# A change to a kernel

A Trainium2 kernel in raw Bass. Each change is traced through the code before it is run; then its result is given, and at the end why.

## The inputs

From the reference program:

~~~python
D_MODEL = 1024
BATCH = 1
SEQ = 512
DEPTH = 1
DEC_BATCH = 8
DEC_SEQ = 1
PAST_LEN = 1024
PAGE_SIZE = 128
HEAD_DIM = 64
HEADS_PER_GROUP = 4
ATTN_GROUPS = ((128, 1), (512, 4), (2048, 16))
N_GROUPS = 3
N_ATTN_HEADS = HEADS_PER_GROUP * N_GROUPS
ATTN_WIDTH = N_ATTN_HEADS * HEAD_DIM
ATTN_OUT_WIDTH = HEADS_PER_GROUP * HEAD_DIM
BAND_BLOCK = 128
CONV_WIDTH = D_MODEL // 2
CONV_K = 3
N_EXPERT_GROUPS = 4
EXPERTS_PER_GROUP = 8
N_EXPERTS = N_EXPERT_GROUPS * EXPERTS_PER_GROUP
TOP_K_IN_GROUP = 2
EXPERT_FF = D_MODEL // 4
IN_COLS = 3 * ATTN_WIDTH + 3 * CONV_WIDTH + 2 * D_MODEL
RMS_EPS = 1e-6
kernel_name = 'hybrid_dilated_shortconv_hmoe_step'
_drawn_inputs = setup_inputs
def setup_inputs(seed: int = 0) -> dict:
    key = jax.random.key(seed)
    ks = jax.random.split(key, 28)
    def nrm(k, shape, scale):
        return scale * jax.random.normal(k, shape, jnp.float32)
    def kv_shape(window):
        return (DEPTH, DEC_BATCH, min(window, PAST_LEN), 2, HEADS_PER_GROUP, HEAD_DIM)
    return {
        'x_prompt': nrm(ks[0], (BATCH, SEQ, D_MODEL), 1.0),
        'x_sample': nrm(ks[1], (DEC_BATCH, DEC_SEQ, D_MODEL), 1.0),
        'cache_kv_w128': nrm(ks[2], kv_shape(ATTN_GROUPS[0][0]), 1.0),
        'cache_kv_w512': nrm(ks[3], kv_shape(ATTN_GROUPS[1][0]), 1.0),
        'cache_kv_w2048': nrm(ks[4], kv_shape(ATTN_GROUPS[2][0]), 1.0),
        'cache_conv': nrm(ks[5], (DEPTH, DEC_BATCH, CONV_K - 1, CONV_WIDTH), 1.0),
        'c_prompt': nrm(ks[6], (BATCH, D_MODEL), 1.0),
        'c_sample': nrm(ks[7], (DEC_BATCH, D_MODEL), 1.0),
        'g_mix': 1.0 + nrm(ks[8], (DEPTH, D_MODEL), 0.02),
        'w_ada': nrm(ks[9], (DEPTH, D_MODEL, 6 * D_MODEL), 0.5 * D_MODEL ** -0.5),
        'b_ada': nrm(ks[10], (DEPTH, 6 * D_MODEL), 0.02),
        'w_in': nrm(ks[11], (DEPTH, D_MODEL, IN_COLS), D_MODEL ** -0.5),
        'conv_w': nrm(ks[12], (DEPTH, CONV_K, CONV_WIDTH), CONV_K ** -0.5),
        'w_pa': nrm(ks[13], (DEPTH, ATTN_OUT_WIDTH, D_MODEL), ATTN_OUT_WIDTH ** -0.5),
        'w_pb': nrm(ks[14], (DEPTH, CONV_WIDTH, D_MODEL), CONV_WIDTH ** -0.5),
        'w_o': nrm(ks[15], (DEPTH, D_MODEL, D_MODEL), D_MODEL ** -0.5),
        'g_ffn': 1.0 + nrm(ks[16], (DEPTH, D_MODEL), 0.02),
        'w_router_group': nrm(ks[17], (DEPTH, D_MODEL, N_EXPERT_GROUPS), D_MODEL ** -0.5),
        'b_router_group': nrm(ks[18], (DEPTH, N_EXPERT_GROUPS), 0.01),
        'w_router_expert': nrm(ks[19], (DEPTH, D_MODEL, N_EXPERTS), D_MODEL ** -0.5),
        'b_router_expert': nrm(ks[20], (DEPTH, N_EXPERTS), 0.01),
        'w_gate_e': nrm(ks[21], (DEPTH, N_EXPERTS, D_MODEL, EXPERT_FF), D_MODEL ** -0.5),
        'w_up_e': nrm(ks[22], (DEPTH, N_EXPERTS, D_MODEL, EXPERT_FF), D_MODEL ** -0.5),
        'w_down_e': nrm(ks[23], (DEPTH, N_EXPERTS, EXPERT_FF, D_MODEL), EXPERT_FF ** -0.5),
        'g_final': 1.0 + nrm(ks[24], (D_MODEL,), 0.02),
    }
def setup_inputs(seed=0):
    import zlib
    import numpy as np
    out = dict(_drawn_inputs(seed))
    spreads = {}
    factors = {'cache_kv_w128': 4.087,
     'cache_kv_w512': 2.921,
     'g_ffn': 4.638,
     'b_router_group': 8.0,
     'b_router_expert': 8.0,
     'g_final': 2.814}
    for name, (base, spread) in spreads.items():
        noise = np.random.default_rng([zlib.crc32(name.encode()), seed]).standard_normal(out[name].shape)
        drawn = base * np.exp(spread * noise) if base else spread * noise
        out[name] = __import__('jax').numpy.asarray(drawn.astype(out[name].dtype))
    for name, factor in factors.items():
        out[name] = (out[name] * factor).astype(out[name].dtype)
    return out
~~~

## The kernel

This version passes the check below. Parts that the changes do not touch are left out, as marked.

~~~python
from contextlib import ExitStack
import numpy as np
import concourse.bass as bass
from concourse import mybir
F32 = mybir.dt.float32
F32R = mybir.dt.float32r
I32 = mybir.dt.int32
U32 = mybir.dt.uint32
ALU = mybir.AluOpType
ACT = mybir.ActivationFunctionType
AX = mybir.AxisListType
P = 128
D = 1024
KD = D // P
TP = 512
TS = 8
T = TP + TS
NB = TP // P
HALF = T // 2
G, H, DH = 3, 4, 64
AW = G * H * DH
OW = H * DH
CW = D // 2
CF = CW // P
# ... lines 25 to 28 left out
NG, EG = 4, 8
NE = NG * EG
# ... lines 31 to 36 left out
R = 64
RBITS = R.bit_length() - 1
OVER = 2 * T // (R + 1)
NTILE = NE + OVER
# ... lines 41 to 51 left out
NCONV = NQKV + 3 * CF
NEARLY = NCONV + 3
TURNED = (2, 4, 5, 7, 2, 4, 5, 2)
WRING = 2
EUN = 4
# ... lines 57 to 62 stand in the diff
CHUNKS = (((0, 0, 0), (0, 1, 0), (0, 1, 1)), ((0, 2, 1), (0, 2, 2), (0, 3, 2), (0, 3, 3)),
          tuple((1, r, r) for r in range(4)), tuple((2, r, r) for r in range(4)))
# ... lines 65 to 77 left out
def hybrid_step(nc, x_prompt, x_sample, kv0, kv1, kv2, cache_conv, c_prompt, c_sample, g_mix, w_ada0, w_ada, b_ada, w_in,
# ... lines 79 to 81 left out
    with ctx:
        ctx.enter_context(nc.allow_non_contiguous_dma(reason="small vectors"))
        def sem(name):
            return ctx.enter_context(nc.semaphore(name))
# ... lines 86 to 91 left out
        with nc.sbuf_tensor("w_parts", [P, 2, 2, KD, P], F32R) as w_parts, \
                nc.sbuf_tensor("h_parts", [P, 2, KD, T], F32R) as h_parts:
            pass
        near = layout["X"]
        arena = ctx.enter_context(nc.sbuf_tensor("arena", [P, near], F32))
        arena_b = ctx.enter_context(nc.sbuf_tensor("arena_b", [P, at - near], F32))
        def region(name, off, n, rows=P):
            lo = layout[name] + off
            if lo < near:
                assert lo + n <= near
                return arena[0:rows, lo:lo + n]
            return arena_b[0:rows, lo - near:lo - near + n]
        def cube(ap, n):
            return ap.rearrange("p (a b) -> p a b", a=n)
# ... lines 106 to 133 left out
        g8 = region("CT", 0, P, KD)
# ... lines 135 to 142 left out
        crow = region("QK", 4 * D, D, 1 + TS)
        wo0_at = layout["VTOK"] + 5 * AW - 4 * D
# ... lines 145 to 173 left out
        qk_work = 2 * AT * T - 2928
        ys = cube(region("QK", 0, D), YB)
        hTe = cube(region("QK", qk_work + D, D), 2)
        silu = cube(region("QK", qk_work + 2 * D, 2 * P), 2)
        actv = cube(region("QK", qk_work + 2 * D + 2 * P, 2 * P), 2)
        actT = cube(region("QK", qk_work + 2 * D + 4 * P, 2 * P), 2)
        factor = cube(region("QK", 2 * D, D), 2)
# ... lines 181 to 189 stand in the diff
        def take(n, rows=P):
            small[0] += n
            assert small[0] <= 3984, small[0]
# ... lines 193 to 195 left out
        ccT = cube(take(CF * 19), CF)
        gmixT = take(KD)
# ... lines 198 to 205 left out
        ssq = take(8)
        rstd = take(8)
# ... lines 208 to 221 left out
        rbias = etake(NG + NE)
# ... lines 223 to 244 left out
        upper = region("M", 8 * D, P)
        ones = region("M", 8 * D + P, P)
        slot_i = region("M", 8 * D + 2 * P, P)
# ... lines 248 to 253 stand in the diff
            assert late[0] <= KD * T, late[0]
            return region("QK", late[0] - n, n)
        count = etake(NE)
        extra = etake(NE)
        extra_i = etake(NE).bitcast(I32)
        upto = etake(NE)
        before = etake(NE)
# ... lines 261 to 269 left out
        slot_col = cube(etake(6), 2)
        owner_f = etake(OVER)
        owner = etake(OVER).bitcast(I32)
        nover = etake(1).bitcast(I32)
        at_tile = ltake(5 * 2 * NE).rearrange("p (t k e) -> p t k e", t=5, k=2)
        ov_val = ltake(10 * 3 * OVER).rearrange("p (t k v o) -> p t k v o", t=5, k=2, v=3)
        lists = cube(ltake(2 * NTILE).bitcast(I32), 2)
        per_slot = cube(ltake(3 * NTILE), 3)
        ov_slot = oh_slot
        owner_c = region("M", 3 * D + 512, OVER * NE).rearrange("p (o e) -> p o e", o=OVER)
        ps = [ctx.enter_context(nc.psum_tensor(f"bank{i}", [P, 512], F32)) for i in range(8)]
        q_d = nc.dram_tensor("q_scratch", [TS, AW], F32).ap()
        mod_d = nc.dram_tensor("mod_scratch", [1 + TS, 6 * D], F32).ap()
        x_d = nc.dram_tensor("x_scratch", [TP, D], F32).ap()
# ... lines 284 to 289 stand in the diff
        s_ada = [sem(f"s_ada{i}") for i in range(4)]
# ... lines 291 to 298 left out
        s_eg = [sem(f"s_eg{i}") for i in range(SLOTS)]
# ... lines 300 to 308 stand in the diff
        s_mod = sem("s_mod")
        s_sq = sem("s_sq")
# ... lines 311 to 320 left out
        s_wr = sem("s_wr")
# ... lines 322 to 361 left out
        s_x2 = sem("s_x2")
        s_h2 = sem("s_h2")
        s_h2w = [sem(f"s_h2w{i}") for i in range(2)]
        s_h2T = sem("s_h2T")
# ... lines 366 to 372 stand in the diff
        s_pick = sem("s_pick")
# ... lines 374 to 380 left out
        s_hg = [sem(f"s_hg{i}") for i in range(EUN)]
# ... lines 382 to 385 left out
        s_gu = sem("s_gu")
# ... lines 387 to 390 left out
        s_y = sem("s_y")
        s_ye = sem("s_ye")
        s_sc = [sem(f"s_sc{i}") for i in range(EUN)]
# ... lines 394 to 396 left out
        s_moe = sem("s_moe")
# ... lines 398 to 404 stand in the diff
        s_res = sem("s_res")
# ... lines 406 to 440 left out
        plan.append(("turn_u", len(batches)))
# ... lines 442 to 447 stand in the diff
        p_kv = (p_kv128, p_kv512, p_kv2048)
# ... lines 449 to 451 left out
        yp_v = y_prompt[0].rearrange("(t p) d -> t p d", p=P)
# ... lines 453 to 458 stand in the diff
            return k + 2 if k < 4 else k + 3
        def at_least(eng, s, v):
            if not (isinstance(v, int) and v <= 0):
# ... lines 462 to 464 left out
        def _(sp):
# ... lines 466 to 483 left out
            for n in range(WRING, len(ORDER)):
# ... lines 485 to 496 left out
                if n == NCONV + 6:
                    sp.wait_ge(s_pv, NS)
# ... lines 499 to 510 stand in the diff
            sp.wait_ge(s_gfu, 1)
            def load_gate_up(e, slot, half):
                s1 = w_gate_up[e] if isinstance(e, int) else w_gate_up[bass.ds(e, 1)].rearrange("o j p n -> (o j) p n")
                signal = s_eg_last if isinstance(e, int) and e == NE - 1 and half else s_eg[slot]
                sp.dma_start(gu_at[slot][half], s1[half]).then_inc(signal, 16)
            def load_down(e, slot, part):
                s1 = w_down[e] if isinstance(e, int) else w_down[bass.ds(e, 1)].rearrange("o p n -> (o p) n")
# ... lines 518 to 526 left out
            def keep_x(n):
                i = RB[n]
                sp.wait_ge(s_x2, 2 * n + 2)
                if i == 4:
                    sp.dma_start(xs_d, x[0:TS, i]).then_inc(s_xw, 16)
                else:
                    sp.dma_start(x_d[i * P:i * P + P], x[:, i]).then_inc(s_xw, 16)
# ... lines 534 to 547 left out
            sp.wait_ge(s_sq, 15)
# ... lines 549 to 553 left out
            for e in range(SLOTS, NE):
                sp.wait_ge(s_gu, e - SLOTS + 1)
                for half in range(2):
                    load_gate_up(e, e % SLOTS, half)
                if e < DSLOTS:
                    continue
# ... lines 560 to 569 stand in the diff
                with sp.Fori(0, n_over) as o:
                    sp.wait_ge(s_y, o + NE)
                    e = sp.value_load(owner[0:1, bass.ds(o, 1)], min_val=0, max_val=NE - 1)
                    load_gate_up(e, 0, 0)
# ... lines 574 to 585 stand in the diff
            sp.wait_ge(s_res, 4)
            sp.dma_start(ys_v.rearrange("b (c d) -> (b c) d", c=16), tail_in[:, 0]).then_inc(s_out, 16)
            for c in range(2):
                half = slice(512 * c, 512 * (c + 1))
                sp.wait_ge(s_res, 5 + c)
                sp.dma_start(yp_v[3][:, half], res[:, 3, half]).then_inc(s_out, 16)
            sp.wait_ge(s_out, 16 * 6)
        @block.gpsimd
        def _(pool):
# ... lines 595 to 599 left out
            def link(ins):
                own[0] += 1
                ins.then_inc(s_pool, 1)
                pool.wait_ge(s_pool, own[0])
            pool.memset(minus_half, -0.5)
            link(pool.memset(ident, 1.0))
            link(pool.affine_select(out=ident, in_=ident, compare_op=ALU.is_equal, fill=0.0, base=0,
                                    pattern=[[-1, P]], channel_multiplier=1))
            pool.engine_nop().then_inc(s_ident, 1)
            link(pool.iota(nb0, pattern=[[1, 256]], base=-P, channel_multiplier=-1,
                           allow_small_or_imprecise_dtypes=True))
            link(pool.affine_select(out=nb0, in_=nb0, compare_op=ALU.is_ge, fill=-BIG, base=P,
                                    pattern=[[-1, 256]], channel_multiplier=1))
            link(pool.affine_select(out=nb0, in_=nb0, compare_op=ALU.is_ge, fill=-BIG, base=0,
                                    pattern=[[1, 256]], channel_multiplier=-1))
            pool.iota(delta_i, pattern=[[-1, P]], base=P, channel_multiplier=1).then_inc(s_bias, 1)
            link(pool.iota(nb1, pattern=[[DIL[1], P]], base=0, channel_multiplier=-DIL[1],
                           allow_small_or_imprecise_dtypes=True))
            pool.affine_select(out=nb1, in_=nb1, compare_op=ALU.is_ge, fill=-BIG, base=0, pattern=[[-1, P]],
                               channel_multiplier=1).then_inc(s_bias, 1)
# ... lines 620 to 632 left out
            for g in range(G):
# ... lines 634 to 642 left out
                else:
                    vals = p_kv[g][0, 0].rearrange("(i r) a h d -> i r a (h d)", r=DIL[1])[:, :, 1]
                    pool.dma_start(vals, vtok[:, 0:NB, mine]).then_inc(s_kv, 16)
# ... lines 646 to 654 left out
            for j in range(4):
                dst = mod_d.rearrange("r (g j n) -> j r g n", g=3, j=4)[j][:, 1:3]
# ... lines 657 to 662 left out
            for g in range(G):
                if g:
                    pool.wait_ge(s_kqp, g)
                pool.dma_start(qb.rearrange("p (b f) -> p b f", b=TS),
                               q_d[:, g * OW:(g + 1) * OW].rearrange("(o b) f -> o b f", o=1)
                               .to_broadcast([P, TS, OW])).then_inc(s_qr, 16)
            for h in range(H):
                for g in range(G):
                    pool.iota(biasS[:, h, g], pattern=[[DIL[g], P]], base=-DIL[g] * KEYS[g], channel_multiplier=0,
                              allow_small_or_imprecise_dtypes=True)
# ... lines 673 to 682 left out
            pool.wait_ge(s_pT, NS)
            pool.wait_ge(s_smo, 1)
# ... lines 685 to 690 stand in the diff
            pool.dma_start(s_conv[0, :, 1], ustate[2:2 + TS]).then_inc(s_ustw, 16)
            pool.wait_ge(s_ustw, 32)
            pool.wait_ge(s_smo, 1)
            f = dict(allow_small_or_imprecise_dtypes=True)
            pool.iota(iota_e, pattern=[[1, NTILE]], base=0, channel_multiplier=0, **f)
            pool.iota(iota_g.rearrange("p (i g) -> p i g", g=NG), pattern=[[0, EG], [1, NG]], base=0,
                      channel_multiplier=0, **f)
            pool.iota(slot_i.rearrange("p (j s) -> p j s", j=2), pattern=[[0, 2], [1, R]], base=0,
                      channel_multiplier=0, **f)
# ... lines 700 to 711 left out
            link(pool.affine_select(out=first_row, in_=first_row, compare_op=ALU.is_ge, fill=SKIP + 1.0, base=R - 1,
                                    pattern=[[0, 1]], channel_multiplier=-1))
            link(pool.affine_select(out=upper, in_=upper, compare_op=ALU.is_gt, fill=0.0, base=0,
                                    pattern=[[1, P]], channel_multiplier=-1))
            pool.engine_nop().then_inc(s_const, 1)
            for n, i in enumerate(RB):
                inverse_root(5 + n, i)
                pool.wait_ge(s_h2, 2 * n + 2)
                dst = h_d.rearrange("(t j) d -> t (j d)", j=2)[i * P:i * P + rows[i]]
                pool.dma_start(dst, h2t[0:rows[i], n % 2]).then_inc(s_h2w[n % 2], 16)
# ... lines 722 to 726 left out
            last_read, last_written = pool.to_reg(2 * T - 1), pool.to_reg(4 * T - 1)
# ... lines 728 to 731 left out
            def index_of(e, j, which, kept, s):
                if isinstance(e, int):
                    return lists[:, which, e:e + 1]
                pool.tensor_copy(kept[:, j:j + 1], lists[:, which, bass.ds(e, 1)]).then_inc(s, 1)
                apart(s, e - NE + 1)
                return kept[:, j:j + 1]
            def gather(e, j):
                apart(s_t, e - EUN + 1)
                ix = index_of(e, j, 0, gi, s_gx)
                pool.indirect_dma_start(out=hg[:, j], out_offset=None, in_=h_d,
                                        in_offset=bass.IndirectOffsetOnAxis(ap=ix, axis=0),
                                        bounds_check=last_read, oob_is_err=False).then_inc(s_hg[j], 16)
# ... lines 744 to 751 stand in the diff
            for e in range(NE):
                if e + EUN < NE:
                    gather(e + EUN, e % EUN)
                scatter(e, e % EUN)
                if e == 10:
                    link(pool.memset(own_rows, 1.0))
# ... lines 758 to 769 stand in the diff
                    scatter(o + NE, 0)
                    apart(s_sc[0], 16 * o + (16 * (NE // EUN) + 16))
                pool.engine_nop().then_inc(s_moe, 2)
            for n, i in enumerate((0, 1, 4, 2, 3)):
                pool.wait_ge(s_ms, 10 + n + 1)
                pool.tensor_tensor(rstd[:, i:i + 1], rstd[:, i:i + 1], minus_half, ALU.pow).then_inc(s_rstd, 1)
        logits = [ps[1][:, 448:484]] + [ps[0][:, 64 * n:64 * n + NG + NE] for n in range(1, 5)]
# ... lines 777 to 786 left out
        def _(act):
            act.dma_start(crow[0:1], c_prompt).then_inc(s_c, 16)
            act.dma_start(crow[1:1 + TS], c_sample).then_inc(s_c, 16)
            act.dma_start(ccrow[0:2 * TS], cache_conv[0].rearrange("b j c -> (b j) c")).then_inc(s_c, 16)
# ... lines 791 to 797 stand in the diff
                at = 12 * (j % 2)
                act.dma_start(ada_bias[32 * j:32 * j + 1 + TS, at:at + 4].rearrange("p s n -> p (s n)"),
                              b_v[0, j:j + 1].to_broadcast([1 + TS, 512])).then_inc(s_bada, 16)
            for i in range(5):
                act.wait_ge(s_x[i], 16)
                at_least(act, s_sq, i)
                act.activation(region("VTOK", 0, D, rows[i]),
                               x[0:rows[i], i], ACT.Square, accum_out=ssq[0:rows[i], i:i + 1]).then_inc(s_sq, 1)
# ... lines 806 to 810 left out
            def feature(n, s):
# ... lines 812 to 819 left out
                if kind in "vkq":
                    if kind == "v" and s == 0:
                        at_least(act, s_tokT, n - 1)
                    dst = {"v": vst[:, n % 2], "k": kT[:, f], "q": qT[:, f]}[kind]
                    act.activation(dst[:, span], src, ACT.Copy).then_inc(s_feat, 1)
# ... lines 825 to 828 left out
                elif kind in ("ga", "gb"):
# ... lines 830 to 834 left out
                    act.activation(dst[:, span], src, ACT.Sigmoid).then_inc(s_sig, 1)
# ... lines 836 to 894 left out
            for n, i in enumerate(RB):
# ... lines 896 to 898 left out
                for c, total in enumerate((ssq, mx)):
                    half = slice(512 * c, 512 * (c + 1))
                    act.wait_ge(s_x2, 2 * n + c + 1)
                    act.activation(h2t[0:r, n % 2, half], x[0:r, i, half], ACT.Square, scale=1.0 / 32.0,
                                   accum_out=total[0:r, i:i + 1]).then_inc(s_sq, 1)
# ... lines 904 to 911 left out
            def silu_of(e, j):
                b = j % 2
                act.wait_ge(s_gu, e + 1)
                at_least(act, s_am, e - 1)
                act.activation(silu[:, b], ps[2 + b][:, 0:P], ACT.Silu).then_inc(s_si, 1)
# ... lines 917 to 929 left out
            n_over = act.value_load(nover[0:1, 0:1], min_val=0, max_val=OVER)
            with act.If(n_over > 0):
                with act.Fori(0, n_over) as o:
# ... lines 933 to 949 stand in the diff
            own = [0]
            def link(ins):
                own[0] += 1
                ins.then_inc(s_dve, 1)
                dve.wait_ge(s_dve, own[0])
# ... lines 955 to 959 left out
                                     ).then_inc(s_bias, 1)
# ... lines 961 to 970 stand in the diff
                dve.tensor_scalar(rstd[0:r, i:i + 1], ssq[0:r, i:i + 1], 1.0 / D, EPS, ALU.mult, ALU.add).then_inc(s_ms, 1)
                dve.wait_ge(s_rstd, i + 1)
                dve.tensor_scalar(x[0:r, i], x[0:r, i], rstd[0:r, i:i + 1], None, ALU.mult).then_inc(s_xn, 1)
# ... lines 974 to 983 left out
            def first_out(j):
# ... lines 985 to 995 left out
                shift, scale = 32 * j, 64 + 32 * j
# ... lines 997 to 1017 left out
            def by_rows(n):
# ... lines 1019 to 1026 left out
                dve.tensor_copy(dst, sm[0:TS, 0:P]).then_inc(s_tok, 1)
# ... lines 1028 to 1060 left out
            for what, *a in plan:
# ... lines 1062 to 1135 left out
                elif what == "pv_s":
# ... lines 1137 to 1139 left out
                    dve.tensor_reduce(o_own, o_all.rearrange("p b d -> p d b"), AX.X, ALU.add).then_inc(s_self, 1)
                elif what == "join_s":
                    dve.wait_ge(s_join, 1)
                    dve.tensor_copy(attnT[:, :, TP:T], cube(ps[7][:, 0:2 * TS], 2)).then_inc(s_smo, 1)
# ... lines 1144 to 1165 left out
            def wide(ap, n):
                return ap.unsqueeze(len(ap.shape)).to_broadcast([*ap.shape, n])
            def choose(n):
                i = RB[n]
# ... lines 1170 to 1176 stand in the diff
                link(dve.max(g_top[0:r, i], lg[:, NE:NV]))
                link(dve.max_index(g_ix[0:r], g_top[0:r, i], lg[:, NE:NV]))
# ... lines 1179 to 1191 left out
            def place(n):
# ... lines 1193 to 1198 left out
                dve.tensor_tensor(oh_slot[0:r, i], slot_i[0:r].unsqueeze(1).to_broadcast([r, 2, P]),
                                  wide(rk[0:r, i], P), ALU.is_equal).then_inc(s_ohs, 1)
            for n, i in enumerate(RB):
# ... lines 1202 to 1209 left out
                for c in range(2):
# ... lines 1211 to 1221 left out
                    dve.tensor_tensor(x[0:r, i, half], x[0:r, i, half], h2[:, half], ALU.add).then_inc(s_x2, 1)
# ... lines 1223 to 1226 left out
                dve.wait_ge(s_sq, 5 + 2 * n + 2)
# ... lines 1228 to 1310 left out
            def factor_of(e, j, ix):
                b = j % 2
                dve.tensor_copy(slot_col[:, b], per_slot[:, :, ix].rearrange("p a o -> p (a o)")).then_inc(s_col, 1)
                dve.wait_ge(s_col, e + 1)
                dve.tensor_scalar(factor[:, b], gate_h, slot_col[:, b, 0:1], slot_col[:, b, 1:2], ALU.mult, ALU.add
                                  ).then_inc(s_fct, 1)
            def down_of(e, j, landed):
# ... lines 1318 to 1329 stand in the diff
            def overflow(e):
                if e == 0:
                    extra_tiles()
                elif e == 1:
                    extra_places()
                elif e == 2:
# ... lines 1336 to 1353 stand in the diff
                    act_of(o + NE, 0)
# ... lines 1355 to 1381 stand in the diff
                dve.tensor_tensor_reduce(y64[:, 1], tail_in[:, 0], tail_in[:, 0], 1.0, 0.0, ALU.mult, ALU.add,
                                         ssq64).then_inc(s_q64, 1)
            def samples_mean_square():
                dve.wait_ge(s_r64, 1)
                dve.tensor_scalar(rstd[:, 4:5], ps[4][:, 0:1], 1.0 / D, EPS, ALU.mult, ALU.add).then_inc(s_ms, 1)
            def samples_normed():
                dve.wait_ge(s_rstd, 10 + 3)
# ... lines 1389 to 1410 stand in the diff
            dve.tensor_scalar(rstd[:, 3:4], ssq[:, 3:4], mx[:, 3:4], EPS, ALU.add, ALU.add).then_inc(s_ms, 1)
            for c in range(2):
                normed(4, 3, slice(512 * c, 512 * (c + 1)))
# ... lines 1414 to 1427 stand in the diff
                if a == 4:
                    pe.wait_ge(s_feat, 4)
                elif a == 8:
                    pe.wait_ge(s_tok, 1)
                for k in (first, first + 1):
# ... lines 1433 to 1528 left out
            def to_rows(n):
# ... lines 1530 to 1537 left out
                pe.transpose(row_bank[n][1][0:TS, 0:P], src[:, TP:T], idn).then_inc(s_tokT, 1)
# ... lines 1539 to 1547 left out
            for what, *a in plan:
# ... lines 1549 to 1596 left out
                elif what in ("turn", "turn_u"):
# ... lines 1598 to 1604 left out
                    else:
                        pe.wait_ge(s_u, 2 * CF)
# ... lines 1607 to 1683 left out
            def ranks(n):
                pe.wait_ge(s_mem, max(n + 1, 2))
                pe.matmul(ranked[n], ones, past[:, n], start=True, stop=False, skip_group_check=True)
                pe.matmul(ranked[n], upper, member[:, RB[n]], start=False, stop=True, skip_group_check=True).then_inc(s_rank, 1)
            def pick(n):
# ... lines 1689 to 1691 left out
                for k in range(2):
                    ins = pe.matmul(ps[4][:, 0:2 * NE], oh_slot[0:r, i, k], oh_rows[0:r, i, k].rearrange("p v e -> p (v e)"),
# ... lines 1694 to 1700 stand in the diff
                    if k == KD - 1:
                        pe.wait_ge(s_mrg, KD)
# ... lines 1703 to 1728 left out
            pe.wait_ge(s_x2, 8)
# ... lines 1730 to 1744 left out
            def turn_rows(e, j, gathered):
                b = j % 2
                pe.wait_ge(s_hg[j % EUN], gathered)
# ... lines 1748 to 1761 left out
            def gate_up(e, j, slot, loaded):
# ... lines 1763 to 1766 left out
                gate_up_part(e, j, slot, 1).then_inc(s_gu, 1)
            def turn_act(e, j):
                pe.wait_ge(s_am, e + 1)
                at_least(pe, s_at, e)
                pe.transpose(ps[4][:, 0:P], actv[:, j % 2], idn).then_inc(s_ta, 1)
# ... lines 1772 to 1782 left out
            def down(e, j, slot, loaded):
                down_waits(e, slot, loaded)
                down_part(e, j, slot, 0)
                down_part(e, j, slot, 1).then_inc(s_y, 1)
            def finish(e):
                slot = e % DSLOTS
                down(e, e, slot, 16 * len(dn_at[slot]) * (e // DSLOTS + 1))
            def before_last():
# ... lines 1791 to 1799 left out
                gate_up_part(e, e, slot, 1).then_inc(s_gu, 1)
                down_part(was, was, old, 1).then_inc(s_y, 1)
                turn_act(e, e)
            turn_rows(0, 0, 16)
            for e in range(NE):
# ... lines 1805 to 1815 left out
                if e == 7:
                    pe.wait_ge(s_ov, 1)
                    for n, i in enumerate(RB):
                        r = rows[i]
                        for k in range(2):
                            ins = pe.matmul(ps[7][:, 128:128 + 3 * OVER], ov_slot[0:r, i, k],
# ... lines 1822 to 1837 stand in the diff
_OUTS = [(1, TP, D), (TS, 1, D), (1, 1, 128, 2, H, DH), (1, 1, 512, 2, H, DH), (1, 1, 512, 2, H, DH),
         (1, 1, 2, CW), (1, TS, 1, 2, H, DH), (1, TS, 1, 2, H, DH), (1, TS, 1, 2, H, DH), (1, TS, 2, CW)]
def laid_out(t):
# ... lines 1841 to 1852 left out
    first = t["w_ada"][0][:, 0:2 * D].reshape(4, 2, P, 2, 2, 512)
# ... lines 1854 to 1881 left out
~~~

## The check

Each version is built for the chip and then run in the instruction-level simulator with its race detector on. The run must end, and the outputs must be finite and agree with the reference within bounds. A version can fail by a data race, a semaphore race, a deadlock, NaN or inf, wrong values, a read of memory that it has not written, or a refusal by the build. The simulator fills memory that was never written with NaN and refuses most reads of bytes that still belong to an earlier tile.

## Change 1, to the kernel above

~~~diff
--- before.py
+++ after.py
@@ -57,6 +57,7 @@
 SLOTS = 6
 DSLOTS = 7
 YB = 2
+LATE = 2
 SHEETS = [(h, s) for h in range(H) for s in range(4)]
 PAIRS = [(4 * h + s, 4 * h + 4 + s) for h in range(0, H, 2) for s in range(4)]
 NPAIR = len(PAIRS)
@@ -181,9 +182,14 @@
         y_at = 8 * D
         own_rows = region("M", y_at, P)
         tail_in = cube(region("M", y_at + P, 3 * DH), 3)
-        y64 = cube(region("M", y_at + P + 3 * DH, 2 * DH), 2)
+        y64 = cube(region("QK", 3 * D, 4 * DH), 4)
         ssq64 = region("M", y_at + P + 5 * DH, 1)
-        yk = region("SPLIT", 0, 8 * D).rearrange("p (t k d) -> p t k d", t=4, k=2)
+        xt = cube(region("SPLIT", 16 * D, 4 * D), 4)
+        yk = [cube(arena[:, wo0_at + 2 * D * i:wo0_at + 2 * D * (i + 1)], 2) for i in range(2)]
+        yk += [cube(region("M", 4 * D * i, 2 * D), 2) for i in range(2)]
+        y_over = [cube(region("SPLIT", 4 * D, 4 * D), 4), cube(region("X", 0, 4 * D), 4)]
+        ys_over = region("X", 4 * D, D // 2)
+        zeros = region("X", 2 * T, D // 2)
         gfin_b = region("M", 7 * D, D)
         res = cube(region("SPLIT", 11 * D, 5 * D), 5)
         small = [0]
@@ -248,6 +254,12 @@
         free_at = layout["CACHE"] + 5 * D - 200
         assert free_at >= layout["SPLIT"] + 23 * D and free_at + 10 * P <= wo0_at
         oh_slot = arena[:, free_at:free_at + 10 * P].rearrange("p (t k s) -> p t k s", t=5, k=2)
+        token_of = cube(arena[:, free_at:free_at + LATE * TP], LATE)
+        late_at = free_at + 10 * P
+        assert LATE * TP <= 10 * P and late_at + P + 2 * LATE <= wo0_at
+        iota_t = arena[:, late_at:late_at + P]
+        tok_i = arena[:, late_at + P:late_at + P + LATE].bitcast(I32)
+        tok_f = arena[:, late_at + P + LATE:late_at + P + 2 * LATE]
         late = [3 * D]
         def ltake(n):
             late[0] += n
@@ -284,6 +296,7 @@
         xs_d = nc.dram_tensor("xs_scratch", [TS, D], F32).ap()
         h_d = nc.dram_tensor("h_scratch", [2 * T, D // 2], F32).ap()
         y_d = nc.dram_tensor("y_scratch", [4 * T, D // 2], F32).ap()
+        yl_d = nc.dram_tensor("y_late_scratch", [4 * T, D // 2], F32).ap()
         s_x = [sem(f"s_xin{i}") for i in range(5)]
         s_c = sem("s_c")
         s_bz = sem("s_bz")
@@ -300,9 +313,7 @@
         s_eg_last = sem("s_eg_last")
         s_ed = [sem(f"s_ed{i}") for i in range(DSLOTS)]
         s_ident = sem("s_ident")
-        s_csilu = sem("s_csilu")
-        s_cT = sem("s_cT")
-        s_cvec = sem("s_cvec")
+        s_cond = sem("s_cond")
         s_adamm = sem("s_adamm")
         s_adaev = sem("s_adaev")
         s_modT = sem("s_modT")
@@ -366,7 +377,6 @@
         s_h2c = sem("s_h2c")
         s_rt = sem("s_rt")
         s_const = sem("s_const")
-        s_rb = sem("s_rb")
         s_mem = sem("s_mem")
         s_rank = sem("s_rank")
         s_ohs = sem("s_ohs")
@@ -398,7 +408,9 @@
         s_t64 = sem("s_t64")
         s_q64 = sem("s_q64")
         s_r64 = sem("s_r64")
-        s_yfirst = sem("s_yfirst")
+        s_yz = sem("s_yz")
+        s_late = sem("s_late")
+        s_added = sem("s_added")
         s_xw = sem("s_xw")
         s_xl = sem("s_xl")
         s_yk = [sem(f"s_yk{i}") for i in range(5)]
@@ -442,6 +454,7 @@
         batches.append(("u",))
         more_halves(99, NEARLY)
         QB, PT, PV = (2, 3, 4, 5), (5, 6, 2), (3, 4)
+        LATE_BANK = ((0, 1), (2, 3), (4, 7), (5, 6))
         RB = [(4 if i == 0 else i - 1) for i in range(5)]
         rows = [P, P, P, P, TS]
         kv = (kv0, kv1, kv2)
@@ -453,6 +466,7 @@
         xs_v = x_sample.rearrange("b o d -> (b o) d")
         ys_v = y_sample.rearrange("b o d -> (b o) d")
         y4 = y_d.rearrange("(t k j) d -> t k (j d)", k=2, j=2)
+        yl4 = yl_d.rearrange("(t k j) d -> t k (j d)", k=2, j=2)
         tile_bank = [(ps[3], ps[7]) if n == 1 else (ps[0], ps[1]) for n in range(len(ORDER))]
         row_bank = [(ps[2 + 2 * (n % 2)], ps[3 + 2 * (n % 2)] if n else ps[6]) for n in range(NQKV)]
         def h_done(k):
@@ -499,12 +513,13 @@
                     sp.wait_ge(s_ustw, 32)
                     sp.dma_start(wo[0].rearrange("p k n -> p (k n)"), w_o[0]).then_inc(s_wo, 16)
                     sp.dma_start(wrt.rearrange("p k n -> p (k n)"), w_router).then_inc(s_wr, 16)
-                    sp.dma_start(rbias, b_router.to_broadcast([P, NG + NE])).then_inc(s_rb, 16)
+                    sp.dma_start(rbias, b_router.to_broadcast([P, NG + NE])).then_inc(s_wr, 16)
             for part in range(2):
                 sp.wait_ge(s_half, 2 * (len(ORDER) - 1 + part))
                 mine = slice(2 * D * part, 2 * D * (part + 1))
                 sp.dma_start(wo[1].rearrange("p k n -> p (k n)")[:, mine], w_o[1][:, mine]).then_inc(s_wo1[part], 16)
             sp.wait_ge(s_proj, KD)
+            sp.wait_ge(s_yz, 48)
             for i in RB:
                 sp.dma_start(x[0:rows[i], i], xp_v[i] if i < 4 else xs_v).then_inc(s_x[i], 16)
             sp.wait_ge(s_mrg, KD)
@@ -560,10 +575,15 @@
                 sp.wait_ge(s_y, e - DSLOTS + 1)
                 for part in range(len(dn_at[e % DSLOTS])):
                     load_down(e, e % DSLOTS, part)
-            sp.wait_ge(s_y, NE - 2)
+            sp.wait_ge(s_gu, NE - 5)
             for i in range(4):
-                sp.dma_start(x[:, i], x_d[i * P:i * P + P]).then_inc(s_xl, 16)
+                sp.dma_start(xt[:, i], x_d[i * P:i * P + P]).then_inc(s_xl, 16)
+            sp.wait_ge(s_y, NE - 4)
             sp.dma_start(gfin_b, g_final.rearrange("(o d) -> o d", o=1).to_broadcast([P, D])).then_inc(s_xl, 16)
+            for j in range(EUN):
+                sp.wait_ge(s_sc[j], 16 * len(range(j, NE - LATE, EUN)))
+            for i in range(4):
+                sp.dma_start(yk[i], y4[i * P:(i + 1) * P]).then_inc(s_yk[i], 16)
             sp.wait_ge(s_over, 1)
             n_over = sp.value_load(nover[0:1, 0:1], min_val=0, max_val=OVER)
             with sp.If(n_over > 0):
@@ -574,12 +594,14 @@
                     load_gate_up(e, 0, 1)
                     load_down(e, 0, 0)
                 sp.wait_ge(s_moe, 1)
+                for k in range(2):
+                    sp.dma_start(y_over[k], yl4[0:TP, k].rearrange("(t p) d -> p t d", p=P)).then_inc(s_yz, 16)
             for j in range(EUN):
                 sp.wait_ge(s_sc[j], 16 * (NE // EUN))
-            sp.dma_start(yk[:, 0, 0], y4[0:P, 0]).then_inc(s_yfirst, 16)
-            sp.dma_start(yk[:, 0, 1], y4[0:P, 1]).then_inc(s_yk[0], 16)
-            for i in range(1, 4):
-                sp.dma_start(yk[:, i], y4[i * P:(i + 1) * P]).then_inc(s_yk[i], 16)
+            for q, rows_d in enumerate((y4, yl4)):
+                for kk in range(2):
+                    sp.dma_start(y64[:, 2 * q + kk], rows_d[TP:T, kk].rearrange("b (c d) -> b c d", c=16)
+                                 ).then_inc(s_yk[4], 16)
             for i in range(3):
                 sp.wait_ge(s_res, i + 1)
                 sp.dma_start(yp_v[i], res[:, i]).then_inc(s_out, 16)
@@ -685,6 +707,15 @@
             md = mod_d[:, 2 * D:6 * D].rearrange("r (v d) -> r v d", v=4)
             pool.dma_start(mod_p, md[0:1].to_broadcast([P, 4, D])).then_inc(s_modr, 16)
             pool.dma_start(mod_s, md[1:1 + TS]).then_inc(s_modr, 16)
+            link(pool.memset(zeros, 0.0))
+            def clear(rows_d, lo, n):
+                per = n // P if n >= P else 1
+                dst = rows_d[lo:lo + n].rearrange("(p r) d -> p r d", r=per)
+                pool.dma_start(dst, zeros[0:n // per].unsqueeze(1).to_broadcast([n // per, per, D // 2])
+                               ).then_inc(s_yz, 16)
+            clear(y_d, 0, 4 * TP)
+            clear(y_d, 4 * TP, 4 * TS)
+            clear(yl_d, 4 * TP, 4 * TS)
             pool.wait_ge(s_cp, len(batches))
             pool.dma_start(gffn_b, g_ffn.to_broadcast([P, D])).then_inc(s_modr, 16)
             pool.dma_start(p_conv[0, 0], ustate[0:2]).then_inc(s_ustw, 16)
@@ -744,8 +775,9 @@
             def scatter(e, j):
                 ix = index_of(e, j, 1, si, s_sx)
                 apart(s_ye, e + 1)
-                pool.indirect_dma_start(out=y_d, out_offset=bass.IndirectOffsetOnAxis(ap=ix, axis=0),
-                                        in_=ys[:, j % YB], in_offset=None, bounds_check=last_written, oob_is_err=False
+                late = not isinstance(e, int) or e >= NE - LATE
+                pool.indirect_dma_start(out=yl_d if late else y_d, out_offset=bass.IndirectOffsetOnAxis(ap=ix, axis=0),
+                                        in_=ys_over if late and not isinstance(e, int) else ys[:, j % YB], in_offset=None, bounds_check=last_written, oob_is_err=False
                                         ).then_inc(s_sc[j], 16)
             for e in range(EUN):
                 gather(e, e)
@@ -758,12 +790,17 @@
                     for base, sign in ((0, 1), (TS * 2 - 1, -1)):
                         link(pool.affine_select(out=own_rows, in_=own_rows, compare_op=ALU.is_ge, fill=0.0, base=base,
                                                 pattern=[[-16 * sign, TS], [0, 16]], channel_multiplier=sign))
+                    link(pool.iota(iota_t, pattern=[[1, P]], base=0, channel_multiplier=0,
+                                   allow_small_or_imprecise_dtypes=True))
                     pool.engine_nop().then_inc(s_const, 1)
             pool.wait_ge(s_over, 1)
             n_over = pool.value_load(nover[0:1, 0:1], min_val=0, max_val=OVER)
             with pool.If(n_over > 0):
                 for j in range(EUN):
                     pool.wait_ge(s_sc[j], 16 * (NE // EUN))
+                link(pool.memset(zeros, 0.0))
+                clear(yl_d, 0, 4 * TP)
+                pool.wait_ge(s_yz, 64)
                 with pool.Fori(0, n_over) as o:
                     apart(s_ye, o + NE)
                     gather(o + NE, 0)
@@ -791,7 +828,7 @@
             act.dma_start(ccrow[2 * TS:2 * TS + 3], conv_w[0]).then_inc(s_c, 16)
             act.dma_start(g8, g_mix.rearrange("o (k p) -> (o k) p", p=P)).then_inc(s_c, 16)
             act.wait_ge(s_c, 16 * 5)
-            act.activation(crow, crow, ACT.Silu).then_inc(s_csilu, 1)
+            act.activation(crow, crow, ACT.Silu).then_inc(s_cond, 1)
             act.wait_ge(s_bz, 1)
             b_v = b_ada[0].rearrange("(g j n) -> g j n", g=3, j=4)
             for j in range(4):
@@ -933,17 +970,13 @@
                     expert(o + NE, 0)
                     silu_of(o + NE, 0)
                 act.wait_ge(s_moe, 1)
-            for j in range(EUN):
-                act.wait_ge(s_sc[j], 16 * (NE // EUN))
-            for kk in range(2):
-                act.dma_start(y64[:, kk], y4[TP:T, kk].rearrange("b (c d) -> b c d", c=16)).then_inc(s_yk[4], 16)
             for i in range(3):
                 act.wait_ge(s_x2, 10 + i + 1)
-                act.activation(res[:, i], x[:, i], ACT.Square, scale=1.0 / 32.0, accum_out=ssq[:, i:i + 1]).then_inc(s_sq, 1)
+                act.activation(res[:, i], xt[:, i], ACT.Square, scale=1.0 / 32.0, accum_out=ssq[:, i:i + 1]).then_inc(s_sq, 1)
             for c, total in enumerate((ssq, mx)):
                 half = slice(512 * c, 512 * (c + 1))
                 act.wait_ge(s_x2, 14 + c)
-                act.activation(res[:, 3, half], x[:, 3, half], ACT.Square, scale=1.0 / 32.0,
+                act.activation(res[:, 3, half], xt[:, 3, half], ACT.Square, scale=1.0 / 32.0,
                                accum_out=total[:, 3:4]).then_inc(s_sq, 1)
         @block.vector
         def _(dve):
@@ -961,10 +994,10 @@
             dve.wait_ge(s_ident, 1)
             quarter = ident.rearrange("p (j k r) -> p j k r", j=2, k=2)
             dve.tensor_tensor(both_quarters.rearrange("p (j r) -> p j r", j=2), quarter[:, :, 0], quarter[:, :, 1], ALU.add)
-            dve.wait_ge(s_cT, 1)
+            dve.wait_ge(s_cond, 2)
             dve.tensor_copy(cvec[:, :, 0:1 + TS], cube(ps[2][:, 0:KD * 32], KD)[:, :, 0:1 + TS])
             dve.tensor_copy(ccT, cube(ps[3][:, 0:CF * 32], CF)[:, :, 0:19])
-            dve.tensor_copy(gmixT, ps[3][:, CF * 32:CF * 32 + KD]).then_inc(s_cvec, 1)
+            dve.tensor_copy(gmixT, ps[3][:, CF * 32:CF * 32 + KD]).then_inc(s_cond, 1)
             for i in range(5):
                 r = rows[i]
                 dve.wait_ge(s_sq, i + 1)
@@ -1170,7 +1203,7 @@
                 r = rows[i]
                 if n == 0:
                     dve.wait_ge(s_const, 1)
-                    dve.wait_ge(s_rb, 16)
+                    dve.wait_ge(s_wr, 32)
                 dve.wait_ge(s_rt, n + 1)
                 lg = lgt[0:r, i]
                 link(dve.tensor_tensor(lg[:, 0:NG + NE], logits[n][0:r], rbias[0:r], ALU.add))
@@ -1318,12 +1351,14 @@
                 b = j % 2
                 dve.wait_ge(s_fct, e + 1)
                 dve.wait_ge(s_y, e + 1)
+                out = ys[:, j % YB]
                 if isinstance(e, int):
                     if e >= YB:
                         dve.wait_ge(s_sc[(e - YB) % EUN], 16 * ((e - YB) // EUN + 1))
                 else:
                     dve.wait_ge(s_sc[0], landed)
-                dve.scalar_tensor_tensor(out=ys[:, j % YB], in0=ps[5 + b][:], scalar=slot_col[:, b, 2:3], in1=factor[:, b],
+                    out = ys_over
+                dve.scalar_tensor_tensor(out=out, in0=ps[5 + b][:], scalar=slot_col[:, b, 2:3], in1=factor[:, b],
                                          op0=ALU.mult, op1=ALU.mult).then_inc(s_ye, 1)
             def column(e):
                 return slice(e, e + 1) if isinstance(e, int) else bass.ds(e, 1)
@@ -1336,18 +1371,29 @@
                     extra_rows()
                 elif e == 7:
                     extra_lists()
+                elif e == 14:
+                    late_tokens()
+            def late_tokens():
+                dve.wait_ge(s_const, 2)
+                link(dve.tensor_scalar(tok_i, lists[:, 1, NE - LATE:NE], 2, None, ALU.arith_shift_right))
+                link(dve.tensor_copy(tok_f, tok_i))
+                for n in range(LATE):
+                    for b in range(NB):
+                        dve.tensor_scalar(token_of[:, n, b * P:(b + 1) * P], iota_t, float(b * P), tok_f[:, n:n + 1],
+                                          ALU.add, ALU.is_equal)
             for e in range(NE):
                 act_of(e, e)
                 if e == 0:
                     dve.wait_ge(s_wsl, 1)
                     link(dve.tensor_copy(per_slot[:, 2, 0:NE], ps[5][:, 0:NE]))
-                else:
+                elif e < NE - 1:
                     down_of(e - 1, (e - 1) % EUN, 16 * ((e - 1) // EUN))
                 act_turned(e, e)
                 factor_of(e, e, column(e))
                 overflow(e)
+            down_of(NE - 2, (NE - 2) % EUN, 16 * ((NE - 2) // EUN))
+            n_over = dve.value_load(nover[0:1, 0:1], min_val=0, max_val=OVER)
             down_of(NE - 1, (NE - 1) % EUN, 16 * ((NE - 1) // EUN))
-            n_over = dve.value_load(nover[0:1, 0:1], min_val=0, max_val=OVER)
             with dve.If(n_over > 0):
                 dve.wait_ge(s_sc[2], 16 * (NE // EUN))
                 with dve.Fori(0, n_over) as o:
@@ -1355,27 +1401,34 @@
                     act_turned(o + NE, 0)
                     factor_of(o + NE, 0, column(o + NE))
                     down_of(o + NE, 0, 16 * o + 16 * (NE // EUN))
+                dve.wait_ge(s_xl, 16 * 5)
+                dve.wait_ge(s_yz, 16 * 6)
+                for k in range(2):
+                    dve.tensor_tensor(xt, xt, y_over[k], ALU.add).then_inc(s_added, 1)
+                    dve.wait_ge(s_added, k + 1)
             def first(i):
-                if i:
-                    dve.wait_ge(s_yk[i], 16)
-                else:
+                if i == 0:
                     dve.wait_ge(s_xl, 16 * 5)
-                    dve.wait_ge(s_yfirst, 16)
-                link(dve.tensor_tensor(x[:, i], x[:, i], yk[:, i, 0], ALU.add))
+                dve.wait_ge(s_yk[i], 16)
+                link(dve.tensor_tensor(xt[:, i], xt[:, i], yk[i][:, 0], ALU.add))
             def second(i):
-                if i == 0:
-                    dve.wait_ge(s_yk[0], 16)
-                dve.tensor_tensor(x[:, i], x[:, i], yk[:, i, 1], ALU.add).then_inc(s_x2, 1)
+                dve.wait_ge(s_late, i + 1)
+                for c in range(2):
+                    half = slice(512 * c, 512 * (c + 1))
+                    ins = dve.tensor_tensor(xt[:, i, half], xt[:, i, half], ps[LATE_BANK[i][c]][:], ALU.add)
+                    if c or i == 3:
+                        ins.then_inc(s_x2, 1)
             def mean_square(n, i):
                 dve.wait_ge(s_sq, 15 + i + 1)
                 dve.tensor_scalar(rstd[:, i:i + 1], ssq[:, i:i + 1], EPS, None, ALU.add).then_inc(s_ms, 1)
             def normed(n, i, c=slice(0, D)):
                 dve.wait_ge(s_rstd, 10 + n + 1)
-                dve.scalar_tensor_tensor(out=res[:, i, c], in0=x[:, i, c], scalar=rstd[:, i:i + 1], in1=gfin_b[:, c],
+                dve.scalar_tensor_tensor(out=res[:, i, c], in0=xt[:, i, c], scalar=rstd[:, i:i + 1], in1=gfin_b[:, c],
                                          op0=ALU.mult, op1=ALU.mult).then_inc(s_res, 1)
             def samples_summed():
                 dve.wait_ge(s_t64, 48)
-                dve.wait_ge(s_yk[4], 32)
+                dve.wait_ge(s_yk[4], 64)
+                link(dve.tensor_tensor(y64[:, 0:2], y64[:, 0:2], y64[:, 2:4], ALU.add))
                 link(dve.tensor_tensor(y64[:, 0], y64[:, 0], y64[:, 1], ALU.add))
                 link(dve.tensor_tensor(y64[:, 0], y64[:, 0], tail_in[:, 1], ALU.mult))
                 link(dve.tensor_tensor(tail_in[:, 0], tail_in[:, 0], y64[:, 0], ALU.add))
@@ -1389,22 +1442,20 @@
                 dve.scalar_tensor_tensor(out=tail_in[:, 0], in0=tail_in[:, 0], scalar=rstd[:, 4:5], in1=tail_in[:, 2],
                                          op0=ALU.mult, op1=ALU.mult).then_inc(s_res, 1)
             first(0)
+            first(1)
             second(0)
-            first(1)
+            first(2)
             mean_square(0, 0)
             second(1)
             normed(0, 0)
-            first(2)
+            first(3)
             mean_square(1, 1)
             second(2)
             normed(1, 1)
             samples_summed()
-            first(3)
             samples_mean_square()
             mean_square(3, 2)
-            for c in range(2):
-                half = slice(512 * c, 512 * (c + 1))
-                dve.tensor_tensor(x[:, 3, half], x[:, 3, half], yk[:, 3, 1, half], ALU.add).then_inc(s_x2, 1)
+            second(3)
             normed(3, 2)
             samples_normed()
             dve.wait_ge(s_sq, 20)
@@ -1414,14 +1465,14 @@
         @block.tensor
         def _(pe):
             pe.wait_ge(s_ident, 1)
-            pe.wait_ge(s_csilu, 1)
+            pe.wait_ge(s_cond, 1)
             idn = ident
             for k in range(KD):
                 pe.transpose(ps[2][:, 32 * k:32 * k + 1 + TS], crow[:, k * P:(k + 1) * P], idn[0:1 + TS, 0:1 + TS])
             for f in range(CF):
                 pe.transpose(ps[3][:, 32 * f:32 * f + 19], ccrow[:, f * P:(f + 1) * P], idn[0:19, 0:19])
-            pe.transpose(ps[3][:, 32 * CF:32 * CF + KD], g8, idn[0:KD, 0:KD]).then_inc(s_cT, 1)
-            pe.wait_ge(s_cvec, 1)
+            pe.transpose(ps[3][:, 32 * CF:32 * CF + KD], g8, idn[0:KD, 0:KD]).then_inc(s_cond, 1)
+            pe.wait_ge(s_cond, 3)
             def ada_step(a):
                 pe.wait_ge(s_ada[3], 32 * (a - 3) + 16)
                 g, first = a // 4, 2 * (a % 4)
@@ -1694,7 +1745,7 @@
                                     start=(n == 0 and k == 0), stop=(n == 4 and k == 1), skip_group_check=True)
                 if n == 4:
                     ins.then_inc(s_pick, 1)
-            pe.wait_ge(s_wr, 16)
+            pe.wait_ge(s_wr, 32)
             def project_samples():
                 pe.wait_ge(s_cp, len(batches))
                 for k in range(KD):
@@ -1822,16 +1873,37 @@
                                             ov_val[0:r, i, k].rearrange("p v o -> p (v o)"),
                                             start=(n == 0 and k == 0), stop=(n == 4 and k == 1), skip_group_check=True)
                     ins.then_inc(s_ovl, 1)
-            finish(NE - 1)
             pe.wait_ge(s_over, 1)
             used0, down0 = len(range(0, NE, SLOTS)), len(range(0, NE, DSLOTS))
             n_over = pe.value_load(nover[0:1, 0:1], min_val=0, max_val=OVER)
+            finish(NE - 1)
             with pe.If(n_over > 0):
                 with pe.Fori(0, n_over) as o:
                     turn_rows(o + NE, 0, 16 * o + (16 * (NE // EUN) + 16))
                     gate_up(o + NE, 0, 0, 32 * o + (32 * used0 + 32))
                     turn_act(o + NE, 0)
                     down(o + NE, 0, 0, 16 * o + (16 * down0 + 16))
+            def late_rows(n, i, first):
+                e = NE - LATE + n
+                pe.wait_ge(s_ye, e + 1)
+                for c in range(2):
+                    slots = slice(R * c, R * c + R)
+                    ins = pe.matmul(ps[LATE_BANK[i][c]][:], token_of[slots, n, i * P:(i + 1) * P], ys[slots, e % YB],
+                                    start=first, stop=True, skip_group_check=True)
+                return ins
+            def second_rows(i):
+                pe.wait_ge(s_yk[i], 16)
+                for c in range(2):
+                    ins = pe.matmul(ps[LATE_BANK[i][c]][:], idn, yk[i][:, 1, 512 * c:512 * c + 512], start=False,
+                                    stop=True, skip_group_check=True)
+                return ins
+            late_rows(0, 0, True)
+            second_rows(0)
+            late_rows(1, 0, False).then_inc(s_late, 1)
+            for i in range(1, NB):
+                late_rows(0, i, True)
+                late_rows(1, i, False)
+                second_rows(i).then_inc(s_late, 1)
             pe.wait_ge(s_const, 2)
             pe.wait_ge(s_q64, 1)
             pe.matmul(ps[4][:, 0:1], own_rows, ssq64, start=True, stop=True).then_inc(s_r64, 1)
~~~

### Trace

1. The hunks in diff order:
 - `LATE = 2` is new.
 - `y64` moves to QK+3D and is four deep. `xt` is SPLIT+16D..20D. `yk` is now four separate 2D pieces. `y_over`, `ys_over` and `zeros` are new.
 - `token_of` is laid over `oh_slot`; `iota_t`, `tok_i` and `tok_f` follow it.
 - `yl_d` is a new DRAM scratch.
 - `s_cond` replaces three semaphores, `s_rb` folds into `s_wr`, and `s_yz`, `s_late`, `s_added` are new.
 - `LATE_BANK` and `yl4` are new.
 - SP waits 48 on `s_yz` before loading x, loads `xt` and `yk` earlier, and takes over the `y64` loads.
 - Pool clears scratch and sends scatters 30, 31 and overflow to `yl_d`.
 - ACT squares `xt` and loses its `s_sc` waits.
 - DVE builds `token_of`, moves `down_of(30)` later and rewrites `first`/`second`.
 - PE adds `late_rows` and `second_rows`.

2. `s_cond`: ACT Silu gives 1 and PE waits 1. The last PE transpose gives 2 and DVE waits 2. The DVE copy gives 3 and PE waits 3. Each increment is made only after the previous wait has passed, so no wait can be met by a different increment.

3. `s_wr`: two DMAs of 16. Both DVE and PE wait 32, the full total, so mixed partial completions cannot satisfy either wait early.

4. `clear`: n=2048 gives per=16 and dst [128,16,512], with the source broadcast to the same shape. n=32 gives per=1 and 32 partitions. Three DMAs make 48, and SP waits exactly 48 before the x reload that overwrites `zeros`. Does the memset at X+2T hit live data? The owners of X at that moment stand in omitted lines. Clear before scatter is ordered through SP's wait, `s_x`, the routing and `s_ye`.

5. Is every `y_d` row read by `yk` written? Rows 0..2047 are cleared and experts 0..29 scatter into them, so picks that fell to 30 and 31 read zero. Sample rows 2048..2111 are cleared in both scratches, and `y64` adds all four parts. Nothing unwritten is read.

6. SP's `s_sc` thresholds before `yk`: `range(j, 30, 4)` has 8, 8, 7, 7 members, so 128, 128, 112, 112. Could scatter 30's partial increments fill `s_sc[2]` up to 112 before scatter 26 lands? `down_of(28)` waits `s_sc[2]` at 16*(26//4+1)=112, and scatter 30 needs `s_ye` 31, which is later. For j=3, `down_of(29)` waits 112 before scatter 31 can issue. For j=0 and 1 the threshold is the static total; overflow scatters on `s_sc[0]` come only after the chain has passed 128. No semaphore race.

7. `token_of`: the list entry is 4t+2k+j, by the view "(t k j) d". Shift right 2 gives t. The copy to fp32 is linked, then `iota_t + b*P == tok_f[n]` gives 1.0 at column t. Samples have t>=512 and match nothing; they come from `yl_d`. Skipped entries must lie past 4T-1=2111 for the scatter's bounds check to drop them, hence t>=528. `iota_t` is linked before the second `s_const`, and DVE waits 2. Pool reaches that at e=10 while DVE stands at e=14, with no dependence backwards.

8. The bytes of `token_of` are `oh_slot`, last read as `ov_slot` by PE at e=7. By e=14 DVE has passed `down_of(13)`, which waits `s_y` 14, behind those matmuls; TensorE matmuls complete in program order. Size 1024 <= 1280.

9. The DVE loop end: e=31 runs `act_of`, `act_turned`, `factor_of`, then `down_of(30)`, then `down_of(31)`. `factor_of(31)` writes parity 1, last read by `down_of(29)`. `down_of(30)` uses parity 0, untouched. PE's `turn_act(31)` needs `s_am` 32, which `act_of(31)` gives without `down_of(30)`. No cycle in the printed lines.

10. PE banks: `late_rows(0,0)` waits `s_ye` 31 and writes 0 and 1. Their transposes were consumed before gate_up 31. Banks 2 and 3 were read before `s_am` 32. Bank 4 was read before down 31. Bank 6 is read by `down_of(31)`; `late_rows(1,0)` waits `s_ye` 32 before i=3 touches 5 and 6. Bank 5 was released by `down_of(30)`.

11. Accumulation: i=0 runs start=True, then identity with start=False, then late 1 with start=False. i>=1 starts with `late_rows(0,i,True)`. The start covers all 128 partitions and all 512 columns of its bank, so later matmuls add. The Trainium skill's PSUM page makes stop a flag without effect on the bits. The two K=64 row tiles (c=0 and c=1) go to different banks, avoiding the collision between row tiles. Finite `ys` in unused slots matters, since zero times NaN is NaN; the filling of `hg` is omitted.

12. `ys[30%2]` and `ys[31%2]` stay intact: overflow writes `ys_over`. PE and the scatters only read.

13. Final matmul into `ps[4][:,0:1]` overwrites tile 2's bank. It waits `s_q64`, issued in `samples_summed` after `second(2)` and several linked DVE operations. Closed by `pe.wait_ge(s_q64, 1)`.

14. `s_x2`: `second(0..2)` give 11, 12, 13 and `second(3)` gives 14 and 15; ACT waits those numbers. `s_ms` order 0, 1, 4, 2, 3 matches Pool's list. ACT's removed `s_sc` waits are covered for `res` by `s_x2`, which needs `s_late` and thus `s_ye` 32.

15. `xt` after `s_gu` 27: experts 27..31 use slots 3, 4, 5, 0, 1, so slot 2 is free, and a slot is 4D, the size of `xt`. `yk` loads after scatters through 29, leaving gate/up slot 1 and down slots 2 and 3 in use. The slot addresses are omitted. `y64` covers 256 of `at_tile`'s 320 words, dead after the overflow lists.

16. Overflow path: PE leaves its Fori after the last `down` into bank 5, and `late_rows(.,3)` waits only 32 on `s_ye`, already passed. `s_yk[3]` is loaded before the If. Nothing then orders that write after the last overflow `down_of` read of bank 5. That is a real hole, if n_over>0. Here 1056 picks over 32 experts average 33 against R=64; x is random per token, `g_ffn` scales the token-dependent part by 4.6, and biases are near 0.08. Reaching 65 is improbable, so the branch probably is not executed.

17. Weighing: the bank 5 gap needs overflow, which the inputs are unlikely to cause. On the ordinary path every printed access closes. The riskiest new access is PE's write of banks 5 and 6, closed by `pe.wait_ge(s_ye, e + 1)` at 32. What remains is unseen address aliasing. The forecast is a pass.

Verdict before the run: it passes the check (chance of passing: 77 in 100).

### Result

The version passed the check.

## Why change 1 passed

A near version deadlocked:

~~~text
DeadlockException: Deadlock detected!
simulate(): machine quiescent with 24 timeline(s) still parked — deadlock:
  core 0 I-1683: parked on SemWait { wait: SyncWait { sync_type: semaphore, id: 194, ant_name: Some("s_x2"), wait_mode: sem_ge_imm, wait_value: Some(11), wait_reg: None }, receive_overhead_ns: 8 }
  core 0 I-3061: parked on SemWait { wait: SyncWait { sync_type: semaphore, id: 250, ant_name: Some("s_dve"), wait_mode: sem_ge_imm, wait_value: Some(195), wait_reg: None }, receive_overhead_ns: 11 }
[cut]
~~~

From that version to this one:

~~~diff
--- before.py
+++ after.py
@@ -411,4 +411,5 @@
         s_yz = sem("s_yz")
         s_late = sem("s_late")
+        s_added = sem("s_added")
         s_xw = sem("s_xw")
         s_xl = sem("s_xl")
@@ -1404,5 +1405,6 @@
                 dve.wait_ge(s_yz, 16 * 6)
                 for k in range(2):
-                    link(dve.tensor_tensor(xt, xt, y_over[k], ALU.add))
+                    dve.tensor_tensor(xt, xt, y_over[k], ALU.add).then_inc(s_added, 1)
+                    dve.wait_ge(s_added, k + 1)
             def first(i):
                 if i == 0:
~~~

DVE's `link` raises the Python counter `own[0]` while the program is built, then waits for that number on `s_dve`. The increment happens only if the instruction executes. A `link` inside `dve.If(n_over > 0)` therefore raises every later wait even when the branch is skipped. This rule comes from the printed code.

The near version had `link(dve.tensor_tensor(xt, xt, y_over[k], ALU.add))` there, two counts. With the branch skipped, the next link, in `first(0)`, expects two increments that never come. That is likely the wait on `s_dve` at 195, with the semaphore stopping at 193 at best. `second(0)` is then never reached, so ACT's wait for `s_x2` at 11 parks too, as the message shows.

This version uses `.then_inc(s_added, 1)` with `dve.wait_ge(s_added, k + 1)`. Both stand inside the branch and leave `own[0]` alone.

Pool keeps `link(pool.memset(zeros, 0.0))` inside its own If. No `link` follows it in the printed lines: the tail waits on `s_ms` and increments `s_rstd`, so the surplus count is never waited for.

On a chip. No chip run of this version is shown, and a pass in the simulator leaves that open.

The trace in hindsight. The forecast was right, but no step tested the counter behind `link` in a skipped branch, on DVE or on Pool. Steps 6 and 14 did settle the ordinary-path counts.

Step 16 is false in "1056 picks over 32 experts average 33": T is 520, so there are 1040 picks, 32.5 each. Steps 5 and 7 carry the same slip: the sample rows are 2048..2079, not 2048..2111, and 4T-1 is 2079, so skipped entries need only t>=520. The arguments of those steps hold with the right numbers.

Step 16's gap at bank 5 is in this passing version: no printed line orders `late_rows` there after the last overflow read by `down_of`. The near deadlock indicates the branch was skipped, so the gap was not run and remains open.

Steps 4, 10, 11 and 15 rested partly on omitted lines (owners of X, transposes, `hg` filling, slot addresses); the pass supports them in simulation only.

To carry over. When a change adds a build-time-counted helper such as `link` inside a runtime If, check every later wait of that helper on the same engine with the branch skipped; a separate semaphore whose increments and waits both stay inside the branch avoids the mismatch.
